# A change to a kernel

A Trainium2 kernel in Tile for eight cores. Each change is traced through the code before it is run; then its result is given, and at the end why.

## The inputs

From the reference program:

~~~python
D_MODEL = 1024
BATCH = 1
SEQ = 1024
DEPTH = 1
N_ATTN_HEADS = 8
HEAD_DIM = 64
ATTN_WIDTH = N_ATTN_HEADS * HEAD_DIM
N_CONV_GROUPS = 8
CONV_GROUP_DIM = 64
CONV_WIDTH = N_CONV_GROUPS * CONV_GROUP_DIM
CONV_KSIZE = 3
D_FF = 2816
Q_BLOCK = 128
N_SUBLAYERS = 3
N_MOD = 3
EPS = 1e-6
FFN_RES_WEIGHT = 0.5
MIX_IN_WIDTH = 3 * CONV_WIDTH + 3 * ATTN_WIDTH + 2 * D_MODEL
kernel_name = "hybrid_shortconv_stickbreaking_macaron_block"
_drawn_inputs = setup_float32
def setup_float32(seed: int = 0) -> dict:
    key = jax.random.key(0)
    ks = jax.random.split(key, 24)
    f32 = jnp.float32
    L, D = DEPTH, D_MODEL
    def nrm(k, shape, s):
        return jax.random.normal(k, shape, f32) * s
    return {
        "x": nrm(ks[0], (BATCH, SEQ, D), 1.0),
        "c": nrm(ks[1], (BATCH, D), 1.0),
        "w_ada": nrm(ks[2], (L, D, N_SUBLAYERS * N_MOD * D), 0.5 * D ** -0.5),
        "b_ada": nrm(ks[3], (L, N_SUBLAYERS * N_MOD * D), 0.02),
        "norm1_g": 1.0 + nrm(ks[4], (L, D), 0.02),
        "ffn1_w_gu": nrm(ks[5], (L, D, 2 * D_FF), D ** -0.5),
        "ffn1_w_down": nrm(ks[6], (L, D_FF, D), D_FF ** -0.5),
        "norm2_g": 1.0 + nrm(ks[7], (L, D), 0.02),
        "w_mix_in": nrm(ks[8], (L, D, MIX_IN_WIDTH), D ** -0.5),
        "b_merge": nrm(ks[9], (L, 2, D), 0.02),
        "conv_w": nrm(ks[10], (L, CONV_KSIZE, CONV_WIDTH), CONV_KSIZE ** -0.5),
        "w_conv_out": nrm(ks[11], (L, CONV_WIDTH, D), CONV_WIDTH ** -0.5),
        "w_attn_out": nrm(ks[12], (L, ATTN_WIDTH, D), ATTN_WIDTH ** -0.5),
        "w_out": nrm(ks[13], (L, D, D), D ** -0.5),
        "norm3_g": 1.0 + nrm(ks[14], (L, D), 0.02),
        "ffn2_w_gu": nrm(ks[15], (L, D, 2 * D_FF), D ** -0.5),
        "ffn2_w_down": nrm(ks[16], (L, D_FF, D), D_FF ** -0.5),
        "final_g": 1.0 + nrm(ks[17], (D,), 0.02),
    }
def setup_float32(seed=0):
    import zlib
    import numpy as np
    out = dict(_drawn_inputs(seed))
    spreads = {}
    factors = {'norm1_g': 8.0,
     'norm2_g': 7.217,
     'b_merge': 8.0,
     'norm3_g': 64.0,
     'final_g': 8.093,
     'w_attn_out': 3.04}
    for name, (base, spread) in spreads.items():
        noise = np.random.default_rng([zlib.crc32(name.encode()), seed]).standard_normal(out[name].shape)
        drawn = base * np.exp(spread * noise) if base else spread * noise
        out[name] = __import__('jax').numpy.asarray(drawn.astype(out[name].dtype))
    for name, factor in factors.items():
        out[name] = (out[name] * factor).astype(out[name].dtype)
    return out
def setup_inputs():
    return {k: jnp.asarray(v).astype(jnp.bfloat16) for k, v in setup_float32(0).items()}
~~~

## The kernel

This version passes the check below. Lines that stand in the diff are not repeated here, as marked.

~~~python
import concourse.bass as bass
import concourse.tile as tile
from concourse import mybir
BF = mybir.dt.bfloat16
F32 = mybir.dt.float32
ALU = mybir.AluOpType
AF = mybir.ActivationFunctionType
AX = mybir.AxisListType
GROUPS = [list(range(8))]
ALL = ("core_a", "core_b", "hbm")
P = 128
H = 64
EPS = 1e-6
HS = 2816 // 8
HT = ((0, 128), (128, 128), (256, 96))
NEG = -1.0e30
def input_shard_spec():
    return {
        "x": (None, ALL, None),
        "c": (None, ALL),
        "w_ada": (None, ALL, None),
        "ffn1_w_down": (None, ALL, None),
        "ffn2_w_down": (None, ALL, None),
    }
def kernel(tc, ins, outs):
    nc = tc.nc
    pid = nc.sync.partition_id()
    pidv = nc.vector.partition_id()
    paced = []
    def load(out, in_, depth=0, eng=None):
        i = (eng or nc.sync).dma_start(out=out, in_=in_)
        if depth:
            if len(paced) >= depth:
                tc.add_manual_dep(i.ins, paced[-depth].ins.name,
                                  mybir.DependencyInfo(mybir.DependencyClass.Sync, mybir.DependencyReason.DATA),
                                  reason="pace weight loads")
            paced.append(i)
        return i
    with (
        tc.sbuf_pool(name="wp", bufs=1) as wp,
        tc.sbuf_pool(name="ap", bufs=1) as ap,
# ... lines 42 to 47 stand in the diff
        def b2(name):
            return pa.tile([P, 1024], F32, name=name, tag="b2")
        craw = ap.tile([P, 1], BF, name="craw")
        load(craw[:], ins["c"][0, :].rearrange("(p o) -> p o", o=1))
        xr = ap.tile([P, 1024], BF, name="xr", tag="t0")
        load(xr[:], ins["x"][0, :, :])
        wada = wp.tile([P, 9216], BF, name="wada", tag="Wg")
        load(wada[:, 0:2048], ins["w_ada"][0, :, 0:2048])
        vec = ap.tile([P, P], BF, name="vec")
        load(vec[0:72, :], ins["b_ada"][0, :].rearrange("(j p) -> j p", p=P))
        for i, nm in enumerate(("norm1_g", "norm2_g", "norm3_g")):
            load(vec[72 + 8 * i:80 + 8 * i, :], ins[nm][0, :].rearrange("(j p) -> j p", p=P))
        load(vec[96:112, :], ins["b_merge"][0, :, :].rearrange("t (j p) -> (t j) p", p=P), eng=nc.gpsimd)
        load(vec[112:124, :], ins["conv_w"][0, :, :].rearrange("t (j p) -> (t j) p", p=P), eng=nc.gpsimd)
        fgr = ap.tile([8, P], BF, name="fgr")
        load(fgr[:], ins["final_g"][:].rearrange("(j p) -> j p", p=P), eng=nc.gpsimd)
        def load_gu(nm, tag, depth=0):
            w = wp.tile([P, 8, 2, HS], BF, name=nm + "_s", tag=tag)
            src = ins[nm][0, :, :].rearrange("(k p) (g n) -> p k g n", p=P, g=2)
            for k in range(8):
                load(w[:, k, :, :], src[:, k, :, bass.ds(pid * HS, HS)], depth)
            return w
        def load_dn(nm, tag, depth=0):
            w = wp.tile([P, 3, 1024], BF, name=nm + "_s", tag=tag)
            src = ins[nm][0, :, :]
            for t in range(2):
                load(w[:, t, :], src[t * P:(t + 1) * P, :], depth)
            load(w[0:96, 2, :], src[256:352, :], depth)
            return w
        D = 3
        wgu1 = load_gu("ffn1_w_gu", "wgu1")
        wd1 = load_dn("ffn1_w_down", "wd1", D)
        for i in range(2048, 9216, 1024):
            load(wada[:, i:i + 1024], ins["w_ada"][0, :, i:i + 1024], D)
        ident = ap.tile([P, P], BF, name="ident")
        nc.gpsimd.memset(ident[:], 0.0)
        nc.gpsimd.affine_select(out=ident[:], in_=ident[:], pattern=[[-1, P]], compare_op=ALU.not_equal,
                                fill=1.0, base=0, channel_multiplier=1)
        nhalf = ap.tile([P, 1], F32, name="nhalf")
        nc.vector.memset(nhalf[:], -0.5)
        epst = ap.tile([P, 1], F32, name="epst")
        nc.vector.memset(epst[:], EPS)
        ones = ap.tile([P, P], BF, name="ones")
        nc.vector.memset(ones[:], 1.0)
        neg1 = ap.tile([P, P], BF, name="neg1")
# ... lines 93 to 107 stand in the diff
            ps = b1("psada" + tag)
            for j in range(lo, hi):
                nc.tensor.matmul(ps[:, 2 * (j - lo):2 * (j - lo) + 2], lhsT=wada[:, j * P:(j + 1) * P], rhs=chl[:],
                                 start=True, stop=True)
            mine = ap.tile([P, n], F32, name="mine" + tag)
            nc.vector.tensor_reduce(mine[:], ps[:, 0:2 * n].rearrange("p (n t) -> p n t", t=2), AX.X, ALU.add)
            every = ap.tile([P, 8, n], F32, name="every" + tag)
            with tc.collective(replica_groups=GROUPS, shared_outs=[every[:]], sems=1, stream="ada" + tag) as cc:
# ... lines 116 to 122 stand in the diff
            gs = ap.tile([P, 8], F32, name="gs%d" % i)
            nc.vector.scalar_tensor_tensor(gs[:], in0=mod[:, 24 * i + 8:24 * i + 16], scalar=1.0,
                                           in1=vecT[:, 72 + 8 * i:80 + 8 * i], op0=ALU.add, op1=ALU.mult)
            return gs
        def gate_half(i):
# ... lines 128 to 135 stand in the diff
        ms = ap.tile([P, 1], F32, name="ms")
# ... lines 137 to 144 stand in the diff
            nc.tensor.transpose(pst[:, d * P:(d + 1) * P], xn[:, d * P:(d + 1) * P], ident[:])
        xnf = xnT[:].rearrange("p a b -> p (a b)")
        nc.vector.tensor_copy(xnf[:, 0:512], pst[:, 0:512])
        nc.scalar.copy(xnf[:, 512:1024], pst[:, 512:1024])
        xT = ap.tile([P, 8, P], BF, name="xT")
        pst2 = b1("pst2", [P, 1024], BF)
# ... lines 151 to 156 stand in the diff
                incs = []
                for i in range(chunks):
                    s = slice(i * m, (i + 1) * m)
                    incs.append(cc.remote_dma_broadcast_einops(
                        dst[:, n, s, :, :], src[:, s, n * H:(n + 1) * H], remote_sem=cc.sems[i],
                        repeat="R p k f -> S p k R f"))
                for i in range(chunks):
                    cc.wait_inc(cc.sems[i], incs[i], acquire=[dst[:, n, i * m:(i + 1) * m, :, :]])
# ... lines 165 to 171 stand in the diff
        scr = ap.tile([P, 1], F32, name="scr")
        def table(func, after):
            nc.scalar.activation(scr[0:after.shape[0], :], after, func, scale=0.0, bias=epst[0:after.shape[0], :])
        def rows(n):
# ... lines 176 to 188 stand in the diff
        def down(hT, wd, recv, n, name):
            with tc.collective(replica_groups=GROUPS, shared_outs=[recv[:, n, :, :, :]], sems=8, stream=name) as cc:
                incs = []
                for d in range(8):
                    pd = b1("pd")
                    for t, (h0, hn) in enumerate(HT):
                        nc.tensor.matmul(pd[:], lhsT=wd[0:hn, t, d * P:(d + 1) * P], rhs=hT[0:hn, t, n, :],
                                         start=t == 0, stop=t == 2)
                    part = sp.tile([P, 8, H], BF, name="part", tag="part", bufs=8)
                    pf = part[:].rearrange("p a b -> p (a b)")
                    nc.scalar.copy(pf, pd[:])
                    incs.append(cc.remote_dma_broadcast_einops(
# ... lines 201 to 216 stand in the diff
            nc.vector.tensor_tensor(t[:], h[:, :, rs], cols(gs[:], 8, f), ALU.mult)
            return t
        def inverse_rms(sq, inv, rs, after=None):
            f = rs.stop - rs.start
            pss = b1("pss")
            for d in range(8):
                nc.tensor.matmul(pss[:, 0:f], lhsT=ones[:], rhs=sq[:, d, :], start=d == 0, stop=d == 7)
            rt = sp.tile([P, H], F32, name="rt", tag="rt", bufs=2)
            nc.scalar.activation(rt[:, 0:f], pss[:, 0:f], AF.Sqrt, scale=1.0 / 1024, bias=epst[:])
            if after is not None:
                table(after, rt[:, 0:1])
            nc.vector.reciprocal(inv[:, rs], rt[:, 0:f])
        def modulated(n, t, inv, i, u, m=4):
            for c in range(0, 8, m):
                w = sp.tile([P, m, H], F32, name="mw", tag="ccs", bufs=2)
                nc.vector.tensor_tensor(w[:], t[:, c:c + m, :], inv[:, rows(n)].unsqueeze(1).broadcast_to([P, m, H]), ALU.mult)
                nc.vector.tensor_tensor(u[:, c:c + m, rows(n)], w[:], cols(mod[:, 24 * i + c:24 * i + c + m], m, H), ALU.add)
        h1 = ap.tile([P, 8, P], F32, name="h1", tag="hA")
        u2 = ap.tile([P, 8, P], BF, name="u2", tag="umod")
# ... lines 236 to 257 stand in the diff
            load(wcv[:, k, :], wmi[:, k, 0:1536], D)
        wqk = wp.tile([P, 8, 1024], BF, name="wqk", tag="Wqkv_a")
        for k in range(8):
            load(wqk[:, k, :], wmi[:, k, 1536:2560], D)
        wv = wp.tile([P, 8, 512], BF, name="wv", tag="Wqkv_b")
        for k in range(0, 8, 2):
            load(wv[:, k:k + 2, :], wmi[:, k:k + 2, 2560:3072], D)
        wgt = wp.tile([P, 8, 2048], BF, name="wgt", tag="Wg")
        for g in range(2):
            for k in range(8):
                load(wgt[:, k, g * 1024:(g + 1) * 1024], wmi[:, k, 3072 + g * 1024:4096 + g * 1024], D)
        woo = ap.tile([P, 2, 4, 1024], BF, name="woo", tag="A2")
        wco, wao = woo[:, 0, :, :], woo[:, 1, :, :]
        for w, nm in ((wco, "w_conv_out"), (wao, "w_attn_out")):
            src = ins[nm][0, :, :].rearrange("(k p) n -> p k n", p=P)
            for k in range(4):
                load(w[:, k, :], src[:, k, :], D)
        wout = [wp.tile([P, 4, 1024], BF, name="wout0", tag="wgu1"), wp.tile([P, 4, 1024], BF, name="wout1", tag="wd1")]
        src = ins["w_out"][0, :, :].rearrange("(k p) n -> p k n", p=P)
        for k in range(8):
# ... lines 278 to 336 stand in the diff
        vs = ap.tile([P, 8, 64], BF, name="vs")
        nc.vector.tensor_copy(vs[:].rearrange("p a b -> p (a b)"), pv[:])
        qt = ap.tile([P, 8, P], BF, name="qt", tag="t0")
        kt = ap.tile([P, 8, P], BF, name="kt", tag="t1")
        vh = ap.tile([P, 8, 64], BF, name="vh")
        with tc.collective(replica_groups=GROUPS, shared_outs=[qt[:], kt[:], vh[:]], sems=3, stream="qkv") as cc:
            incs = []
            for i, (dst, src) in enumerate(((kt, qks[:, 1, :, :, :]), (qt, qks[:, 0, :, :, :]), (vh, vs[:]))):
                s = src.rearrange("p c t f -> p (c t) f") if i < 2 else src
# ... lines 346 to 353 stand in the diff
        vv = ap.tile([P, 8, 2, 64], BF, name="vv")
        for i in range(2):
            nc.vector.tensor_copy(vv[:, :, i, :], vh[:])
        def banks(lo):
            return [(a, b) for a, b in ((lo, 512), (max(lo, 512), 1024)) if a < b]
        def segs(lo):
            return [(lo, lo + P)] + banks(lo + P)
        tris = ap.tile([P, 8192], BF, name="tris", tag="A4")
        spo = [sum(1024 - i * P for i in range(j)) - j * P for j in range(8)]
        sao = [4608 + sum(896 - i * P for i in range(j)) - (j + 1) * P for j in range(7)]
        att = wp.tile([P, 4608 + 4 * 1024], BF, name="att", tag="Wg")
        def spt(j, a, b):
            return tris[:, spo[j] + a:spo[j] + b]
        def sall(j, a, b):
# ... lines 368 to 373 stand in the diff
            for a, b in segs(lo):
                diag = a == lo
                nc.tensor.matmul(ps[:, a:b], lhsT=kz[:, lo:lo + P], rhs=qf[:, a:b], start=True, stop=not diag)
                if diag:
                    nc.tensor.matmul(ps[:, a:b], lhsT=ident[:], rhs=maskn[:], start=False, stop=True)
            spf = sp.tile([P, 1024], F32, name="spf", tag="spf", bufs=2)
            nc.scalar.activation(spf[:, lo:1024], ps[:, lo:1024], AF.Softplus, scale=0.125)
            nc.vector.scalar_tensor_tensor(dt(j, lo, 1024), in0=ps[:, lo:1024], scalar=0.125, in1=spf[:, lo:1024],
                                           op0=ALU.mult, op1=ALU.subtract)
            nc.gpsimd.tensor_copy(spt(j, lo, 1024), spf[:, lo:1024])
            if j > 0:
# ... lines 385 to 404 stand in the diff
                nc.tensor.matmul(ps[:, a:b], lhsT=ident[:], rhs=dt(j, a, b), start=True, stop=False)
                if a > lo:
                    nc.tensor.matmul(ps[:, a:b], lhsT=neg1[:], rhs=sall(j, a, b), start=False, stop=False)
# ... lines 408 to 429 stand in the diff
            t0 = sp.tile([P, P], F32, name="cv", tag="ccs", bufs=2)
            nc.vector.tensor_scalar(t0[:], vc[:, a, 0:P], vecT[:, 112 + a:113 + a], None, ALU.mult)
            for i in range(1, 3):
                nc.vector.scalar_tensor_tensor(t0[:], in0=vc[:, a, i:P + i], scalar=vecT[:, 112 + 4 * i + a:113 + 4 * i + a],
                                               in1=t0[:], op0=ALU.mult, op1=ALU.add)
            nc.vector.tensor_tensor(yc[:, a, :], cbs[:, a, :], t0[:], ALU.mult)
        def outproj(w, y, n, d0, name):
            ps = b1(name, [P, 4, H])
            for d in range(4):
                for k in range(4):
                    nc.tensor.matmul(ps[:, d, :], lhsT=w[:, k, (d0 + d) * P:(d0 + d + 1) * P], rhs=y[:, k, rows(n)],
                                     start=k == 0, stop=k == 3)
            return ps
# ... lines 443 to 451 stand in the diff
        u3a = wp.tile([P, 2, 8, 8, H], BF, name="u3a", tag="Wconv")
        mg = ap.tile([P, 8, P], BF, name="mg", tag="t1")
# ... lines 454 to 486 stand in the diff
        inv4 = ap.tile([P, P], F32, name="inv4")
        oT = ap.tile([P, 8, P], BF, name="oT", tag="t2")
        oall = [wp.tile([H, 8, 1024], BF, name="oall0", tag="Wg"), wp.tile([32, 8, 1024], BF, name="oall1", tag="Wconv"),
                wp.tile([32, 8, 1024], BF, name="oall2", tag="Wqkv_a")]
        outv = outs[0][0, :, :].rearrange("(r p) d -> p r d", p=P)
# ... lines 492 to 507 stand in the diff
            with tc.collective(replica_groups=GROUPS, shared_outs=[rv], sems=4, stream=name) as cc:
                incs = []
                for c in range(4):
                    pd = b1("pd")
                    for e in range(2):
                        d = 2 * c + e
                        for t, (h0, hn) in enumerate(HT):
                            nc.tensor.matmul(pd[:, e * 256:(e + 1) * 256], lhsT=wd2[0:hn, t, d * P:(d + 1) * P],
                                             rhs=hT2[0:hn, t, 1, :].rearrange("p (r f) -> p r f", f=H)[:, :, q * 32:(q + 1) * 32],
                                             start=t == 0, stop=t == 2)
                    part = sp.tile([P, 8, 2, 32], BF, name="part", tag="part", bufs=8)
                    nc.scalar.copy(part[:], pd[:].rearrange("p (e r f) -> p r e f", e=2, r=8))
                    incs.append(cc.remote_dma_broadcast_einops(
                        rv[:, c, :, :, :], part[:], remote_sem=cc.sems[c], rearrange="R p S e f -> S p R e f"))
                    between(c)
                for c in range(4):
                    cc.wait_inc(cc.sems[c], incs[c], acquire=[rv[:, c, :, :, :]])
            return rv
        def reduce4(q, rv, c, sq):
            ys = b1("ys", [P, 2, 32])
            rs = slice(H + q * 32, H + (q + 1) * 32)
            for r in range(8):
                nc.tensor.matmul(ys[:].rearrange("p a b -> p (a b)"), lhsT=ident[:], rhs=rv[:, c, r, :, :].rearrange("p e f -> p (e f)"),
                                 start=r == 0, stop=r == 7)
            for e in range(2):
                d = 2 * c + e
# ... lines 534 to 549 stand in the diff
        rb = down4(1, "d21b", lambda c: reduce4(0, ra, c, sq4[0]))
        for q, rv in ((0, ra), (1, rb)):
            rs = slice(H + q * 32, H + (q + 1) * 32)
            if q:
                for c in range(4):
# ... lines 555 to 558 stand in the diff
~~~

## The check

Each version is built for the chip and then run in the instruction-level simulator with its race detector on. The run must end, and the outputs must be finite and agree with the reference within bounds. A version can fail by a data race, a semaphore race, a deadlock, NaN or inf, wrong values, a read of memory that it has not written, or a refusal by the build. The simulator fills memory that was never written with NaN and refuses most reads of bytes that still belong to an earlier tile. Tile gives a tile its slot at its first write; tiles of one tag take their slots in the order in which the code first writes them, while other ready work may be reordered; a deadlock over slots is found when the kernel is built. The race detector takes semaphore waits and drains, with what follows from them, as order. Queue order serves between TensorE's matmuls and transposes, except in the row-tile case below; on another engine it does not order a compute instruction's write after an earlier compute instruction's read, whatever the distance. It also counts as data races, when nothing orders them, two engines on one PSUM bank and 32-partition quadrant, reads included; two matmuls from different row tiles of one tiling mode into one bank and quadrant; and two Pool instructions in which different Q7 cores both read or both write the same 16 partitions, the cores being counted from each operand's start partition. A wait on an engine's compute instruction covers its earlier compute instructions. Most reads of SBUF or PSUM bytes last written under another tensor's name are refused, padding included.

## Change 1, to the kernel above

~~~diff
--- before.py
+++ after.py
@@ -42,6 +42,7 @@
         tc.sbuf_pool(name="sp", bufs=3) as sp,
         tc.psum_pool(name="pb", bufs=4) as pb,
         tc.psum_pool(name="pa", bufs=2) as pa,
+        tc.manual_schedule(engines={mybir.EngineType.PE, mybir.EngineType.Activation, mybir.EngineType.DVE}),
     ):
         def b1(name, shape=None, dt=F32):
             return pb.tile(shape or [P, 512], dt, name=name, tag="b1")
@@ -93,15 +94,26 @@
         nc.vector.memset(neg1[:], -1.0)
         zer = ap.tile([P, P], BF, name="zer")
         nc.vector.memset(zer[:], 0.0)
+        hsel = ap.tile([P, 2], F32, name="hsel")
+        nc.vector.memset(hsel[:], 0.0)
+        nc.vector.memset(hsel[0:64, 0:1], 1.0)
+        nc.vector.memset(hsel[64:128, 1:2], 1.0)
+        hmask = ap.tile([P, 1], F32, name="hmask")
+        nc.vector.tensor_copy(hmask[:], hsel[:, bass.ds(pidv % 2, 1)])
+        halo = ap.tile([P, 9, 8], F32, name="halo")
+        nc.vector.memset(halo[:, 0, :], 0.0)
+        tri = ap.tile([P, P], BF, name="tri")
+        nc.gpsimd.affine_select(out=tri[:], in_=neg1[:], pattern=[[-1, P]], compare_op=ALU.is_gt,
+                                fill=0.0, base=0, channel_multiplier=1)
+        maskn = ap.tile([P, P], BF, name="maskn")
+        nc.gpsimd.affine_select(out=maskn[:], in_=zer[:], pattern=[[1, P]], compare_op=ALU.is_gt,
+                                fill=NEG, base=0, channel_multiplier=-1)
         cact = ap.tile([P, 1], F32, name="cact")
         nc.scalar.activation(cact[:], craw[:], AF.Silu)
         chl = ap.tile([P, 2], BF, name="chl")
         nc.vector.tensor_copy(chl[:, 0:1], cact[:])
         nc.vector.tensor_tensor(chl[:, 1:2], cact[:], chl[:, 0:1], ALU.subtract)
-        psv = b1("psv", [P, P], BF)
-        nc.tensor.transpose(psv[:, 0:124], vec[0:124, :], ident[0:124, 0:124])
         vecT = ap.tile([P, 124], F32, name="vecT")
-        nc.vector.tensor_copy(vecT[:], psv[:, 0:124])
         mod = ap.tile([P, 72], F32, name="mod")
         def ada(lo, hi, tag):
             n = hi - lo
@@ -116,7 +128,9 @@
                 (recv,) = cc.sems
                 inc = cc.remote_dma_broadcast_einops(every[:], mine[:], remote_sem=recv, repeat="R p f -> S p R f")
                 cc.wait_inc(recv, inc, acquire=[every[:]])
-            red = ap.tile([P, n], F32, name="red" + tag)
+            return lo, hi, every
+        def ada_sum(lo, hi, every):
+            red = ap.tile([P, hi - lo], F32, name="red%d" % lo)
             nc.vector.tensor_reduce(red[:], every[:].rearrange("p r f -> p f r"), AX.X, ALU.add)
             nc.vector.tensor_tensor(mod[:, lo:hi], red[:], vecT[:, lo:hi], ALU.add)
         def gscale(i):
@@ -128,8 +142,6 @@
             gh = ap.tile([P, 8], F32, name="gh%d" % i)
             nc.vector.tensor_scalar(gh[:], mod[:, 24 * i + 16:24 * i + 24], 0.5, None, ALU.mult)
             return gh
-        ada(0, 16, "a")
-        gs1 = gscale(0)
         junk = sp.tile([P, 1024], BF, name="junk", tag="w2", bufs=2)
         ssq = ap.tile([P, 1], F32, name="ssq")
         nc.scalar.activation(junk[:], xr[:], AF.Square, accum_out=ssq[:])
@@ -137,8 +149,12 @@
         nc.vector.tensor_scalar(ms[:], ssq[:], 1.0 / 1024, EPS, ALU.mult, ALU.add)
         inv1 = ap.tile([P, 1], F32, name="inv1")
         nc.gpsimd.tensor_tensor(inv1[:], ms[:], nhalf[:], ALU.pow)
+        ada_a = ada(0, 16, "a")
+        psv = b1("psv", [P, P], BF)
+        nc.tensor.transpose(psv[:, 0:124], vec[0:124, :], ident[0:124, 0:124])
         xn = ap.tile([P, 1024], BF, name="xn", tag="t1")
         nc.vector.tensor_scalar(xn[:], xr[:], inv1[:, 0:1], None, ALU.mult)
+        nc.vector.tensor_copy(vecT[:], psv[:, 0:124])
         xnT = ap.tile([P, 8, P], BF, name="xnT", tag="t2")
         pst = b1("pst", [P, 1024], BF)
         for d in range(8):
@@ -151,6 +167,12 @@
         for d in range(8):
             nc.tensor.transpose(pst2[:, d * P:(d + 1) * P], xr[:, d * P:(d + 1) * P], ident[:])
         nc.scalar.copy(xT[:].rearrange("p a b -> p (a b)"), pst2[:])
+        psf = b1("psf", [P, 8], BF)
+        nc.tensor.transpose(psf[:], fgr[:], ident[0:8, 0:8])
+        ada_sum(*ada_a)
+        gs1 = gscale(0)
+        fgT = ap.tile([P, 8], F32, name="fgT")
+        nc.vector.tensor_copy(fgT[:], psf[:])
         def gather(src, dst, n, chunks, name):
             m = 8 // chunks
             with tc.collective(replica_groups=GROUPS, shared_outs=[dst[:, n, :, :, :]], sems=chunks, stream=name) as cc:
@@ -165,7 +187,7 @@
         xna = ap.tile([P, 2, 8, 8, H], BF, name="xna", tag="A2")
         for n in range(2):
             gather(xnT, xna, n, 4, "xg%d" % n)
-        for n in range(2):
+        def mod1(n):
             for k in range(8):
                 v = xna[:, n, k, :, :].rearrange("p r f -> p (r f)")
                 nc.vector.tensor_scalar(v, v, gs1[:, k:k + 1], mod[:, k:k + 1], ALU.mult, ALU.add)
@@ -176,13 +198,15 @@
             return slice(n * H, (n + 1) * H)
         def cols(v, m, f):
             return v.unsqueeze(2).broadcast_to([P, m, f])
-        def gate_up(u, wgu, hT, n, t):
+        def gate_up(u, wgu, hT, n, t, hook=None):
             h0, hn = HT[t]
             pg, pu = b1("pg"), b1("pu")
             for g, ps in ((0, pg), (1, pu)):
                 for k in range(8):
                     nc.tensor.matmul(ps[0:hn, :], lhsT=wgu[:, k, g, h0:h0 + hn],
                                      rhs=u[:, n, k, :, :].rearrange("p r f -> p (r f)"), start=k == 0, stop=k == 7)
+                if g == 0 and hook is not None:
+                    hook()
             sg = sp.tile([P, 512], F32, name="sg", tag="spf", bufs=2)
             nc.scalar.activation(sg[0:hn, :], pg[0:hn, :], AF.Silu)
             nc.vector.tensor_tensor(hT[0:hn, t, n, :], pu[0:hn, :], sg[0:hn, :], ALU.mult)
@@ -201,16 +225,16 @@
                         recv[:, n, d, :, :], part[:], remote_sem=cc.sems[d], rearrange="R p S f -> S p R f"))
                 for d in range(8):
                     cc.wait_inc(cc.sems[d], incs[d], acquire=[recv[:, n, d, :, :]])
-        def residual(n, recv, h, hprev, gh):
-            sq = sp.tile([P, 8, H], BF, name="sq", tag="sq", bufs=2)
-            for d in range(8):
+        def residual(n, recv, h, hprev, gh, sq, ds):
+            for d in ds:
                 ysum = sp.tile([P, H], F32, name="ysum", tag="ysum", bufs=2)
                 nc.vector.tensor_reduce(ysum[:], recv[:, n, d, :, :].rearrange("p r f -> p f r"), AX.X, ALU.add)
                 nc.vector.scalar_tensor_tensor(h[:, d, rows(n)], in0=ysum[:], scalar=gh[:, d:d + 1],
                                                in1=hprev[:, d, rows(n)], op0=ALU.mult, op1=ALU.add)
                 if d % 2:
                     nc.scalar.activation(sq[:, d - 1:d + 1, :], h[:, d - 1:d + 1, rows(n)], AF.Square)
-            return sq
+        def new_sq():
+            return sp.tile([P, 8, H], BF, name="sq", tag="sq", bufs=2)
         def scaled(h, gs, rs):
             f = rs.stop - rs.start
             t = sp.tile([P, 8, f], F32, name="hn", tag="w2", bufs=2)
@@ -236,22 +260,26 @@
         inv2 = ap.tile([P, P], F32, name="inv2")
         hT1 = ap.tile([P, 3, 2, 512], BF, name="hT1", tag="hT")
         recv1 = ap.tile([P, 2, 8, 8, H], BF, name="recv1", tag="A4")
-        for t in range(3):
+        mod1(0)
+        for t in range(2):
             gate_up(xna, wgu1, hT1, 0, t)
-        ada(16, 72, "b")
+        mod1(1)
+        gate_up(xna, wgu1, hT1, 0, 2)
+        ada_b = ada(16, 72, "b")
+        down(hT1, wd1, recv1, 0, "d10")
+        gate_up(xna, wgu1, hT1, 1, 0)
+        ada_sum(*ada_b)
         gh1, gh2, gh3 = gate_half(0), gate_half(1), gate_half(2)
         gs2, gs3 = gscale(1), gscale(2)
-        down(hT1, wd1, recv1, 0, "d10")
-        sq = residual(0, recv1, h1, xT, gh1)
-        gate_up(xna, wgu1, hT1, 1, 0)
+        sq = new_sq()
+        residual(0, recv1, h1, xT, gh1, sq, range(0, 4))
+        gate_up(xna, wgu1, hT1, 1, 1)
+        residual(0, recv1, h1, xT, gh1, sq, range(4, 8))
         hs = scaled(h1, gs2, rows(0))
-        inverse_rms(sq, inv2, rows(0), AF.Silu)
+        gate_up(xna, wgu1, hT1, 1, 2)
+        inverse_rms(sq, inv2, rows(0))
         modulated(0, hs, inv2, 1, u2)
-        gate_up(xna, wgu1, hT1, 1, 1)
-        gate_up(xna, wgu1, hT1, 1, 2)
-        table(AF.Sqrt, hT1[0:96, 2, 1, 0:1])
         down(hT1, wd1, recv1, 1, "d11")
-        sq = residual(1, recv1, h1, xT, gh1)
         wmi = ins["w_mix_in"][0, :, :].rearrange("(k p) n -> p k n", p=P)
         wcv = wp.tile([P, 8, 1536], BF, name="wcv", tag="Wconv")
         for k in range(8):
@@ -278,59 +306,62 @@
             load(wout[k // 4][:, k % 4, :], src[:, k, :], D)
         wgu2 = load_gu("ffn2_w_gu", "Wqkv_a", D)
         wd2 = load_dn("ffn2_w_down", "Wqkv_b", D)
-        tri = ap.tile([P, P], BF, name="tri")
-        nc.gpsimd.affine_select(out=tri[:], in_=neg1[:], pattern=[[-1, P]], compare_op=ALU.is_gt,
-                                fill=0.0, base=0, channel_multiplier=1)
-        maskn = ap.tile([P, P], BF, name="maskn")
-        nc.gpsimd.affine_select(out=maskn[:], in_=zer[:], pattern=[[1, P]], compare_op=ALU.is_gt,
-                                fill=NEG, base=0, channel_multiplier=-1)
-        psf = b1("psf", [P, 8], BF)
-        nc.tensor.transpose(psf[:], fgr[:], ident[0:8, 0:8])
-        fgT = ap.tile([P, 8], F32, name="fgT")
-        nc.vector.tensor_copy(fgT[:], psf[:])
-        hsel = ap.tile([P, 2], F32, name="hsel")
-        nc.vector.memset(hsel[:], 0.0)
-        nc.vector.memset(hsel[0:64, 0:1], 1.0)
-        nc.vector.memset(hsel[64:128, 1:2], 1.0)
-        hmask = ap.tile([P, 1], F32, name="hmask")
-        nc.vector.tensor_copy(hmask[:], hsel[:, bass.ds(pidv % 2, 1)])
-        def mixin(ps, w, c0, cnt, n, bias=None):
-            for c in range(cnt):
-                if bias is not None:
-                    nc.tensor.matmul(ps[:, c, :], lhsT=vec[0:124, :],
-                                     rhs=ident[0:124, bias + c:bias + c + 1].broadcast_to([124, H]), start=True, stop=False)
-                for k in range(8):
-                    nc.tensor.matmul(ps[:, c, :], lhsT=w[:, k, c0 + c * P:c0 + (c + 1) * P],
-                                     rhs=u2[:, k, rows(n)], start=bias is None and k == 0, stop=k == 7)
-            return ps
+        def column(ps, w, c0, c, n, bias=None):
+            if bias is not None:
+                nc.tensor.matmul(ps[:, c, :], lhsT=vec[0:124, :],
+                                 rhs=ident[0:124, bias + c:bias + c + 1].broadcast_to([124, H]), start=True, stop=False)
+            for k in range(8):
+                nc.tensor.matmul(ps[:, c, :], lhsT=w[:, k, c0 + c * P:c0 + (c + 1) * P],
+                                 rhs=u2[:, k, rows(n)], start=bias is None and k == 0, stop=k == 7)
         vc = ap.tile([P, 4, P + 2], F32, name="vc")
         cbs = ap.tile([P, 4, P], F32, name="cbs")
         def conv_in(n):
-            pcc = mixin(b1("pcc", [P, 8, H]), wcv, 512, 8, n)
+            pcc = b1("pcc", [P, 8, H])
+            for c in range(8):
+                column(pcc, wcv, 512, c, n)
             ccs = sp.tile([P, 4, H], F32, name="ccs", tag="ccs", bufs=2)
             nc.scalar.copy(ccs[:], pcc[:, 0:4, :])
-            nc.vector.tensor_tensor(vc[:, :, 2 + n * H:2 + (n + 1) * H], pcc[:, 4:8, :], ccs[:], ALU.mult)
-            pcb = mixin(b1("pcb", [P, 4, H]), wcv, 0, 4, n)
+            pcb = b1("pcb", [P, 4, H])
+            for c in range(4):
+                column(pcb, wcv, 0, c, n)
             nc.scalar.copy(cbs[:, :, rows(n)], pcb[:])
+            return lambda: nc.vector.tensor_tensor(vc[:, :, 2 + n * H:2 + (n + 1) * H], pcc[:, 4:8, :], ccs[:], ALU.mult)
         th = ap.tile([P, 16, P], F32, name="th")
-        def gates(n):
-            pgt = b2("pgt").rearrange("p (c f) -> p c f", f=H)
+        def gate_steps(n):
             for g in range(2):
-                mixin(pgt[:, g * 8:(g + 1) * 8, :], wgt, g * 1024, 8, n, bias=96 + 8 * g)
-            return nc.scalar.activation(th[:, :, rows(n)], pgt, AF.Tanh, scale=0.5)
+                pgt = b1("pgt", [P, 8, H])
+                for c in range(8):
+                    column(pgt, wgt, g * 1024, c, n, bias=96 + 8 * g)
+                    if c == 7:
+                        nc.scalar.copy(th[:, 8 * g:8 * g + 8, rows(n)], pgt[:])
+                    yield
+        def gate_tanh(n):
+            nc.scalar.activation(th[:, :, rows(n)], th[:, :, rows(n)], AF.Tanh, scale=0.5)
         qks = ap.tile([P, 2, 4, 2, P], BF, name="qks", tag="hB")
         def qk_in(n):
-            pqk = mixin(b1("pqk", [P, 8, H]), wqk, 0, 8, n)
+            pqk = b1("pqk", [P, 8, H])
             v = pqk[:].rearrange("p (g c) f -> p g c f", g=2)
-            nc.scalar.copy(qks[:, :, :, 0, rows(n)], v)
-            nc.vector.tensor_copy(qks[:, :, :, 1, rows(n)], v)
-        conv_in(0)
-        qk_in(0)
+            for g in (1, 0):
+                for c in range(4):
+                    column(pqk, wqk, 0, 4 * g + c, n)
+                yield
+            for t in range(2):
+                nc.scalar.copy(qks[:, 1, :, t, rows(n)], v[:, 1, :, :])
+                nc.vector.tensor_copy(qks[:, 0, :, t, rows(n)], v[:, 0, :, :])
+            yield
+        vc0 = conv_in(0)
+        qk0 = qk_in(0)
+        next(qk0)
+        sq = new_sq()
+        residual(1, recv1, h1, xT, gh1, sq, range(8))
         hs = scaled(h1, gs2, rows(1))
-        inverse_rms(sq, inv2, rows(1), AF.Tanh)
+        vc0()
+        inverse_rms(sq, inv2, rows(1), AF.Softplus)
+        next(qk0)
         modulated(1, hs, inv2, 1, u2)
-        gates(0)
-        qk_in(1)
+        next(qk0)
+        for _ in qk_in(1):
+            pass
         pv = b1("pv")
         for k in range(8):
             nc.tensor.matmul(pv[:], lhsT=u2[:, k, :], rhs=wv[:, k, :], start=k == 0, stop=k == 7)
@@ -346,8 +377,13 @@
                 incs.append(cc.remote_dma_broadcast_einops(dst[:], s, remote_sem=cc.sems[i], rearrange="R p S f -> S p R f"))
             for i, dst in enumerate((kt, qt, vh)):
                 cc.wait_inc(cc.sems[i], incs[i], acquire=[dst[:]])
-        gates(1)
-        table(AF.Softplus, th[:, 0, H:H + 1])
+        conv_in(1)()
+        hal = ap.tile([P, 4, 2], F32, name="hal")
+        nc.vector.tensor_copy(hal[:], vc[:, :, P:P + 2])
+        with tc.collective(replica_groups=GROUPS, shared_outs=[halo[:, 1:9, :]], sems=1, stream="halo") as cc:
+            i0 = cc.remote_dma_broadcast_einops(halo[:, 1:9, :], hal[:].rearrange("p a b -> p (a b)"),
+                                                remote_sem=cc.sems[0], repeat="R p f -> S p R f")
+            cc.wait_inc(cc.sems[0], i0, acquire=[halo[:, 1:9, :]])
         qf = qt[:].rearrange("p r f -> p (r f)")
         kz = ap.tile([P, 1024], BF, name="kz", tag="t2")
         nc.vector.tensor_scalar(kz[:], kt[:].rearrange("p r f -> p (r f)"), hmask[:, 0:1], None, ALU.mult)
@@ -368,6 +404,7 @@
             return tris[:, sao[j] + a:sao[j] + b]
         def dt(j, a, b):
             return att[:, spo[j] + a:spo[j] + b]
+        fill = (x for n in range(2) for x in gate_steps(n))
         for j in range(7, -1, -1):
             lo = j * P
             ps = b2("pz")
@@ -385,20 +422,15 @@
                 nc.vector.tensor_copy(sall(j - 1, lo, lo + P), spt(j, lo, lo + P))
                 if j < 7:
                     nc.vector.tensor_tensor(sall(j - 1, lo + P, 1024), sall(j, lo + P, 1024), spt(j, lo + P, 1024), ALU.add)
+            for _ in range((0, 1, 2, 3, 4, 4, 5, 5)[7 - j]):
+                next(fill, None)
         table(AF.Exp, spf[:, 0:1])
-        conv_in(1)
-        hal = ap.tile([P, 4, 2], F32, name="hal")
-        nc.vector.tensor_copy(hal[:], vc[:, :, P:P + 2])
-        halo = ap.tile([P, 9, 8], F32, name="halo")
-        nc.vector.memset(halo[:, 0, :], 0.0)
-        with tc.collective(replica_groups=GROUPS, shared_outs=[halo[:, 1:9, :]], sems=1, stream="halo") as cc:
-            i0 = cc.remote_dma_broadcast_einops(halo[:, 1:9, :], hal[:].rearrange("p a b -> p (a b)"),
-                                                remote_sem=cc.sems[0], repeat="R p f -> S p R f")
-            cc.wait_inc(cc.sems[0], i0, acquire=[halo[:, 1:9, :]])
+        for _ in fill:
+            pass
         po = [b1("po0"), b1("po1")]
         for n in range(2):
             nc.tensor.matmul(po[n][:], lhsT=zer[:], rhs=qf[:, n * 512:(n + 1) * 512], start=True, stop=False)
-        for j in range(7, -1, -1):
+        def exponent(j):
             lo = j * P
             ps = b2("pe")
             for a, b in segs(lo):
@@ -408,22 +440,19 @@
                 nc.tensor.matmul(ps[:, a:b], lhsT=tri[:], rhs=spt(j, a, b), start=False, stop=True)
             at = att[:, 4608 + (j % 4) * 1024:5632 + (j % 4) * 1024]
             nc.scalar.activation(at[:, lo:1024], ps[:, lo:1024], AF.Exp)
-            for a, b in banks(lo):
+            return at
+        def weighted(j, at):
+            for a, b in banks(j * P):
                 n = a // 512
                 nc.tensor.matmul(po[n][:, a - n * 512:b - n * 512], lhsT=vv[:, j, :, :].rearrange("p a b -> p (a b)"),
                                  rhs=at[:, a:b], start=False, stop=j == 0)
-        os_ = ap.tile([P, 8, P], BF, name="os_", tag="t2")
-        of = os_[:].rearrange("p a b -> p (a b)")
-        nc.scalar.copy(of[:, 0:512], po[0][:])
-        nc.vector.tensor_copy(of[:, 512:1024], po[1][:])
-        og = ap.tile([P, 8, P], BF, name="og", tag="t0")
-        with tc.collective(replica_groups=GROUPS, shared_outs=[og[:]], sems=1, stream="og") as cc:
-            i0 = cc.remote_dma_broadcast_einops(og[:], os_[:], remote_sem=cc.sems[0], rearrange="R p S f -> S p R f")
-            cc.wait_inc(cc.sems[0], i0, acquire=[og[:]])
-        og2 = ap.tile([P, 4, P], BF, name="og2")
-        ogv = og[:].rearrange("p (a t) f -> p a t f", t=2)
-        nc.vector.tensor_copy(og2[0:64, :, :], ogv[0:64, :, 0, :])
-        nc.vector.tensor_copy(og2[64:128, :, :], ogv[64:128, :, 1, :])
+        at = exponent(7)
+        for j in range(6, -1, -1):
+            nxt = exponent(j)
+            if j in (5, 3):
+                gate_tanh((5 - j) // 2)
+            weighted(j + 1, at)
+            at = nxt
         nc.vector.tensor_copy(vc[:, :, 0:2], halo[:, bass.ds(pidv, 1), :].rearrange("p o (a b) -> p (o a) b", a=4))
         yc = ap.tile([P, 4, P], BF, name="yc")
         for a in range(4):
@@ -443,9 +472,24 @@
         def gated(g, d0, ps, n):
             t = th[:, 8 * g + d0:8 * g + d0 + 4, rows(n)]
             nc.vector.scalar_tensor_tensor(t, in0=t, scalar=1.0, in1=ps[:], op0=ALU.add, op1=ALU.mult)
-        for n in range(2):
+        def conv_out(n):
             for d0 in (0, 4):
                 gated(0, d0, outproj(wco, yc, n, d0, "pya"), n)
+        weighted(0, at)
+        os_ = ap.tile([P, 8, P], BF, name="os_", tag="t2")
+        of = os_[:].rearrange("p a b -> p (a b)")
+        nc.scalar.copy(of[:, 0:512], po[0][:])
+        nc.vector.tensor_copy(of[:, 512:1024], po[1][:])
+        og = ap.tile([P, 8, P], BF, name="og", tag="t0")
+        with tc.collective(replica_groups=GROUPS, shared_outs=[og[:]], sems=1, stream="og") as cc:
+            i0 = cc.remote_dma_broadcast_einops(og[:], os_[:], remote_sem=cc.sems[0], rearrange="R p S f -> S p R f")
+            cc.wait_inc(cc.sems[0], i0, acquire=[og[:]])
+        og2 = ap.tile([P, 4, P], BF, name="og2")
+        ogv = og[:].rearrange("p (a t) f -> p a t f", t=2)
+        conv_out(0)
+        nc.vector.tensor_copy(og2[0:64, :, :], ogv[0:64, :, 0, :])
+        nc.vector.tensor_copy(og2[64:128, :, :], ogv[64:128, :, 1, :])
+        conv_out(1)
         h2 = ap.tile([P, 8, P], F32, name="h2", tag="hB")
         inv3 = ap.tile([P, P], F32, name="inv3")
         u3 = ap.tile([P, 8, P], BF, name="u3", tag="t0")
@@ -454,33 +498,35 @@
         def merged(n, d0):
             gated(1, d0, outproj(wao, og2, n, d0, "pyb"), n)
             nc.vector.tensor_tensor(mg[:, d0:d0 + 4, rows(n)], th[:, d0:d0 + 4, rows(n)], th[:, 8 + d0:12 + d0, rows(n)], ALU.add)
-        def mixed(n, d0, sq):
+        hs = [sp.tile([P, 8, H], F32, name="hn", tag="w2", bufs=2) for n in range(2)]
+        sqs = [new_sq() for n in range(2)]
+        def mixed(n, d0):
             pw = b1("pw", [P, 4, H])
             for d in range(d0, d0 + 4):
                 for k in range(8):
                     nc.tensor.matmul(pw[:, d - d0, :], lhsT=wout[k // 4][:, k % 4, d * P:(d + 1) * P],
                                      rhs=mg[:, k, rows(n)], start=k == 0, stop=k == 7)
-            w = sp.tile([P, 4, H], F32, name="rw", tag="ccs", bufs=2)
-            nc.vector.tensor_tensor(w[:], pw[:], cols(gh2[:, d0:d0 + 4], 4, H), ALU.mult)
-            nc.vector.tensor_tensor(h2[:, d0:d0 + 4, rows(n)], w[:], h1[:, d0:d0 + 4, rows(n)], ALU.add)
-            nc.scalar.activation(sq[:, d0:d0 + 4, :], h2[:, d0:d0 + 4, rows(n)], AF.Square)
+            def rest():
+                w = sp.tile([P, 4, H], F32, name="rw", tag="ccs", bufs=2)
+                hd = h2[:, d0:d0 + 4, rows(n)]
+                nc.vector.tensor_tensor(w[:], pw[:], cols(gh2[:, d0:d0 + 4], 4, H), ALU.mult)
+                nc.vector.tensor_tensor(hd, w[:], h1[:, d0:d0 + 4, rows(n)], ALU.add)
+                nc.scalar.activation(sqs[n][:, d0:d0 + 4, :], hd, AF.Square)
+                nc.vector.tensor_tensor(hs[n][:, d0:d0 + 4, :], hd, cols(gs3[:, d0:d0 + 4], 4, H), ALU.mult)
+            return rest
         for n in range(2):
             for d0 in (0, 4):
                 merged(n, d0)
         table(AF.Sqrt, mg[:, 0, 0:1])
-        sqs = [sp.tile([P, 8, H], BF, name="sq", tag="sq", bufs=2) for n in range(2)]
-        mixed(0, 0, sqs[0])
-        mixed(0, 4, sqs[0])
-        hs = scaled(h2, gs3, rows(0))
-        mixed(1, 0, sqs[1])
+        mixed(0, 0)()
+        mixed(0, 4)()
+        r0 = mixed(1, 0)
         inverse_rms(sqs[0], inv3, rows(0))
-        modulated(0, hs, inv3, 2, u3)
+        r1 = mixed(1, 4)
+        modulated(0, hs[0], inv3, 2, u3)
         gather(u3, u3a, 0, 4, "ug0")
-        mixed(1, 4, sqs[1])
-        hs = scaled(h2, gs3, rows(1))
-        inverse_rms(sqs[1], inv3, rows(1), AF.Silu)
-        modulated(1, hs, inv3, 2, u3)
-        gather(u3, u3a, 1, 4, "ug1")
+        r0()
+        r1()
         hT2 = ap.tile([P, 3, 2, 512], BF, name="hT2", tag="hT")
         recv2 = ap.tile([P, 2, 8, 8, H], BF, name="recv2", tag="A4")
         h3 = ap.tile([P, 8, P], F32, name="h3", tag="hA")
@@ -492,16 +538,18 @@
         def write_out(i, hf, rs):
             f = rs.stop - rs.start
             nc.vector.tensor_tensor(oT[:, :, rs], hf[:], inv4[:, rs].unsqueeze(1).broadcast_to([P, 8, f]), ALU.mult)
-            pt = b1("pt", [P, 1024], BF)
-            for d in range(8):
-                nc.tensor.transpose(pt[0:f, d * P:(d + 1) * P], oT[:, d, rs], ident[:])
-            orow = sp.tile([H, 1024], BF, name="orow", tag="w2", bufs=2)
-            nc.vector.tensor_copy(orow[0:f, 0:512], pt[0:f, 0:512])
-            nc.scalar.copy(orow[0:f, 512:1024], pt[0:f, 512:1024])
-            with tc.collective(replica_groups=GROUPS, shared_outs=[oall[i][:]], sems=1, stream="out%d" % i) as cc:
-                i0 = cc.remote_dma_broadcast_einops(oall[i][:], orow[0:f, :], remote_sem=cc.sems[0], repeat="R p f -> S p R f")
-                cc.wait_inc(cc.sems[0], i0, acquire=[oall[i][:]])
-            nc.sync.dma_start(out=outv[rs], in_=oall[i][:])
+            def send():
+                pt = b1("pt", [P, 1024], BF)
+                for d in range(8):
+                    nc.tensor.transpose(pt[0:f, d * P:(d + 1) * P], oT[:, d, rs], ident[:])
+                orow = sp.tile([H, 1024], BF, name="orow", tag="w2", bufs=2)
+                nc.vector.tensor_copy(orow[0:f, 0:512], pt[0:f, 0:512])
+                nc.scalar.copy(orow[0:f, 512:1024], pt[0:f, 512:1024])
+                with tc.collective(replica_groups=GROUPS, shared_outs=[oall[i][:]], sems=1, stream="out%d" % i) as cc:
+                    i0 = cc.remote_dma_broadcast_einops(oall[i][:], orow[0:f, :], remote_sem=cc.sems[0], repeat="R p f -> S p R f")
+                    cc.wait_inc(cc.sems[0], i0, acquire=[oall[i][:]])
+                nc.sync.dma_start(out=outv[rs], in_=oall[i][:])
+            return send
         def down4(q, name, between):
             rv = recv2[:, 1, :, :, :].rearrange("p d r f -> p (d r f)")[:, q * 2048:(q + 1) * 2048]
             rv = rv.rearrange("p (c r e f) -> p c r e f", c=4, r=8, e=2)
@@ -534,16 +582,23 @@
                 nc.vector.scalar_tensor_tensor(h3[:, d, rs], in0=ys[:, e, :], scalar=gh3[:, d:d + 1],
                                                in1=h2[:, d, rs], op0=ALU.mult, op1=ALU.add)
             nc.scalar.activation(sq[:, 2 * c:2 * c + 2, :], h3[:, 2 * c:2 * c + 2, rs], AF.Square)
-        for t in range(3):
-            gate_up(u3a, wgu2, hT2, 0, t)
+        def norm3_rest():
+            inverse_rms(sqs[1], inv3, rows(1), AF.Silu)
+            modulated(1, hs[1], inv3, 2, u3)
+            gather(u3, u3a, 1, 4, "ug1")
+        gate_up(u3a, wgu2, hT2, 0, 0, norm3_rest)
+        gate_up(u3a, wgu2, hT2, 0, 1)
+        gate_up(u3a, wgu2, hT2, 0, 2)
         down(hT2, wd2, recv2, 0, "d20")
-        sq = residual(0, recv2, h3, h2, gh3)
+        sq = new_sq()
+        residual(0, recv2, h3, h2, gh3, sq, range(0, 4))
         gate_up(u3a, wgu2, hT2, 1, 0)
+        residual(0, recv2, h3, h2, gh3, sq, range(4, 8))
         hf = scaled(h3, fgT, rows(0))
+        gate_up(u3a, wgu2, hT2, 1, 1)
         inverse_rms(sq, inv4, rows(0), AF.Silu)
-        gate_up(u3a, wgu2, hT2, 1, 1)
-        write_out(0, hf, rows(0))
-        gate_up(u3a, wgu2, hT2, 1, 2)
+        emit0 = write_out(0, hf, rows(0))
+        gate_up(u3a, wgu2, hT2, 1, 2, emit0)
         table(AF.Sqrt, hT2[0:96, 2, 1, 0:1])
         sq4 = [sp.tile([P, 8, 32], BF, name="sq4", tag="sq", bufs=2) for q in range(2)]
         ra = down4(0, "d21a", lambda c: None)
@@ -555,4 +610,4 @@
                     reduce4(1, rb, c, sq4[1])
             hf = scaled(h3, fgT, rs)
             inverse_rms(sq4[q], inv4, rs)
-            write_out(1 + q, hf, rs)
+            write_out(1 + q, hf, rs)()
~~~

### Trace

1. The hunks in order.
 - Context: `tc.manual_schedule` for PE, Activation and DVE is added.
 - Constants: `hsel`, `hmask`, `halo` row 0, `tri` and `maskn` are moved up; `vecT` copy is moved down.
 - `ada` is split into a send and `ada_sum` (`mod`, `red`).
 - `psf`/`fgT` are moved up; `mod1(n)` becomes a function.
 - `gate_up` gets a `hook` after the `pg` matmuls (tag b1).
 - `residual` takes `sq` and a range; `new_sq` (tag sq, 2 buffers).
 - The first FFN is re-ordered around `ada_b`.
 - `mixin` becomes `column`; `conv_in` returns its last multiply; `gates` becomes the generator `gate_steps` (b1 `pgt`, `wgt`, `th`) plus `gate_tanh`; `qk_in` becomes a generator.
 - `conv_in(1)` and the halo collective move before attention.
 - The `pz` loop (tag b2) draws from `fill`; the exponent loop is pipelined by one.
 - `os_`/`og` move after `conv_out`'s definition; `mixed` returns `rest`; `hs` is two tiles of tag w2.
 - `write_out` returns `send`; the second FFN uses hooks.

2. Constants. `tri` reads `neg1` and `maskn` reads `zer`, both memset above. `hmask` reads `hsel` after its three memsets, and `halo[:, 0, :]` is memset before the DVE copy at `bass.ds(pidv, 1)`. Rows 1 to 8 come from the collective. Each name has its writer first.

3. `vecT`: does anything read it before the moved copy? `ada` now ends at `return lo, hi, every`; the add with `vecT[:, lo:hi]` is in `ada_sum`, called after `nc.vector.tensor_copy(vecT[:], psv[:, 0:124])`. `gscale(0)` follows too. `mod1(0)` reads `gs1` and `mod[:, 0:8]`, written by then. The question closes on that order.

4. `ada_b` writes `mod[:, 16:72]` in `ada_sum(*ada_b)`. `gate_half` and `gscale(1)`, `gscale(2)` come directly after, and `residual(0, ..., gh1, ...)` after those. `mod1(1)` stands before `gate_up(xna, wgu1, hT1, 1, 0)`, which reads row half 1. Sound.

5. Small tags. `ccs` has 2 buffers: `conv_in(0)` holds one until `vc0()`, and `modulated(1, ...)` takes its `mw` tiles after that call. `sq`: the rows-0 tile is last read by `inverse_rms` before the second `new_sq` is needed. b1 has 4: around `inverse_rms` for rows 1 are `pcc`, `pcb`, `pqk` and `pss`, four at most, with `pcb` already copied out. With `r0` and `r1` pending, `pw`, `pss`, `pw` make three. These fit.

6. The `pz` loop with `fill`. How many steps? `gate_steps` yields 16 per n, 32 in all. The table `(0, 1, 2, 3, 4, 4, 5, 5)` sums to 24, so 8 remain for `for _ in fill` after `table(AF.Exp, ...)`. Each step issues `column(pgt, wgt, ...)`, nine matmuls with the bias, and step 8 of each group copies to `th`. So `wgt` is last read only after the whole `pz` loop.

7. Which slot does `wgt` hold? `wgt = wp.tile([P, 8, 2048], BF, name="wgt", tag="Wg")`, and the pool is `tc.sbuf_pool(name="wp", bufs=1)`. The attention tile is `att = wp.tile([P, 4608 + 4 * 1024], BF, name="att", tag="Wg")`: the same tag, with one slot. Neither line is altered by the diff. Before the change, `gates(0)` and `gates(1)` both preceded the loop, so `wgt` was finished with when `att` was first written.

8. Where is `att` first written? `dt(j, a, b)` returns `att[:, spo[j] + a:...]`, and the DVE `scalar_tensor_tensor(dt(j, lo, 1024), in0=ps[:, lo:1024], ...)` writes it at j = 7, the first trip. It needs the Wg slot, so it waits for the release of `wgt`, and that waits for all 32 gate steps.

9. Can PE run the gate steps meanwhile? First trip, j = 7: PE writes `pz` in b2 slot 0, ACT softplus reads it, DVE's `dt(7)` waits for Wg; fill steps 0. Trip j = 6: `pz` in b2 slot 1; then one fill step. Trip j = 5: `ps = b2("pz")` needs one of the two slots of `pa` (`bufs=2`), and slot 1 is held by the j = 6 `pz`, whose reader `dt(6)` stands behind `dt(7)` on DVE. Slot 0 is read by the waiting `dt(7)` (`in0=ps`), so it is not free either. The manual schedule names PE, so the remaining 31 gate steps stand behind the j = 5 score matmuls in its written order.

10. The cycle: j = 5 `pz` matmul waits for b2 slot 0; slot 0 waits for `dt(7)` on DVE; `dt(7)` waits for the Wg slot; Wg waits for gate steps 2 to 32 on PE; these follow the j = 5 `pz` matmul. Could an omitted line break it? Lines 368 to 373 only precede the score matmuls, and no printed line frees `wgt` earlier or gives `att` another tag. If PE were free to reorder, gate steps could go ahead of j = 5, as `pgt` uses b1 and `th`; the new `manual_schedule` line takes that freedom away. At the last trip nothing changes, since it is never reached.

11. Remaining places. The exponent loop has `po0`, `po1` in two b1 slots, and `weighted(0, at)` carries `stop=j == 0`, so accumulation ends properly. At j = 6 `at` of 7 uses offset 3 of 4 and the next offset 2, so the pipelining by one does not overwrite. w2: `hf` follows the reads of `hs[0]`, and `orow` in `emit0` those of `hs[1]`, whose last reader is in `norm3_rest`. No further fault emerges.

12. Weighing: the found fault is a cycle over the single Wg slot, closed by PE's fixed order and the two b2 slots, present on every schedule that the code permits. It is met when slots are assigned at the build, before any simulated value could matter. The forecast is a deadlock found while the kernel is built.

Verdict before the run: it deadlocks (chance of passing: 4 in 100).

### Result

The version deadlocked.

~~~text
concourse.bass_interp.DeadlockException: Deadlock detected!
Tile og_1673 (needed by I-1675, InstRemoteDMABroadcastHostgenTriggerAnt from kernel.py::484) is waiting for a slot of tag 't0' of pool 'ap' (bufs=1); all of that tag's slots are held by qt_1064.
Tile att_1191 (needed by I-1197, InstTensorScalarPtr from kernel.py::418) is waiting for a slot of tag 'Wg' of pool 'wp' (bufs=1); all of that tag's slots are held by wgt_710.
Tile pz_1220 (needed by I-1221, InstMatmult from kernel.py::413) is waiting for a slot of tag 'b2' of pool 'pa' (bufs=2); all of that tag's slots are held by pz_1192, pz_1200.
If the tiles on a line above must be live at the same time, raise bufs= for their tag or give some of them another tag.
Core 0, ins I-1199, InstTensorCopy from kernel.py::422 deadlocked waiting for instruction I-1197, InstTensorScalarPtr from kernel.py::418 to start in instruction I-1199
Core 0, ins I-1206, InstTensorScalarPtr from kernel.py::418 deadlocked waiting for instruction I-1199, InstTensorCopy from kernel.py::422 to start in instruction I-1206
Core 0, ins I-1208, InstTensorCopy from kernel.py::422 deadlocked waiting for instruction I-1206, InstTensorScalarPtr from kernel.py::418 to start in instruction I-1208
Core 0, ins I-1209, InstTensorTensor from kernel.py::424 deadlocked waiting for instruction I-1199, InstTensorCopy from kernel.py::422 to complete in instruction I-1209
Core 0, ins I-1209, InstTensorTensor from kernel.py::424 deadlocked waiting for instruction I-1208, InstTensorCopy from kernel.py::422 to start in instruction I-1209
Core 0, ins I-1222, InstMatmult from kernel.py::415 deadlocked waiting for instruction I-1221, InstMatmult from kernel.py::413 to start in instruction I-1222
Core 0, ins I-1223, InstMatmult from kernel.py::413 deadlocked waiting for instruction I-1222, InstMatmult from kernel.py::415 to start in instruction I-1223
[cut]
~~~

## Trying a fix

Steps 7 to 10 found this cycle. The message shows it: `att_1191` waits for `Wg`, held by `wgt_710`; `pz_1220` waits for `b2`, held by `pz_1192` and `pz_1200`. `og_1673` waits behind both. `att` needs a slot already free: `Wconv`, after `conv_in(1)`.

~~~diff
--- before.py
+++ after.py
@@ -398,5 +398,5 @@
         spo = [sum(1024 - i * P for i in range(j)) - j * P for j in range(8)]
         sao = [4608 + sum(896 - i * P for i in range(j)) - (j + 1) * P for j in range(7)]
-        att = wp.tile([P, 4608 + 4 * 1024], BF, name="att", tag="Wg")
+        att = wp.tile([P, 4608 + 4 * 1024], BF, name="att", tag="Wconv")
         def spt(j, a, b):
             return tris[:, spo[j] + a:spo[j] + b]
~~~

`wcv` has its last read in `conv_in(1)`, before the `pz` loop, so `att` no longer waits for gate steps. It needs 17408 bytes per partition, within the 24576 of `wcv`, so the pool does not grow. `u3a` takes the slot only after `weighted(0, at)`. The risk is a fault hidden in the later hooks or in left-out lines; their tags `w2`, `sq`, `ccs` and `b1` count out in written order. Chance of passing: 88 in 100.

The patched version passed the check.

The run confirms that with `att` on `Wconv` the build orders every instruction and the check passes, which leaves no second fault for it to report; the patched version was not run on a chip. The patch cures the fault. The gate steps stay spread through the `pz` loop. In exchange, `att` now waits for the reads of `wcv` in `conv_in(1)`, and `u3a` for the last use of `att`; both already came in that written order.

## Why change 1 failed

The rule that decides it: tiles of one tag share `bufs` slots, and a slot is free again only after the last access to its tile. It comes from the kernel's pool lines and the message. In the kernel before the change, `gates(0)` and `gates(1)` both preceded the loop, so `wgt` had no reader left when `att` was first written, and no engine order could close a cycle over `Wg`.

On a chip. The build stops while the instructions are being ordered, so no program exists and nothing reaches a chip.

The trace in hindsight. Steps 7 to 10 decided it: the shared `Wg` tag, the first write of `att` at j = 7, the two b2 slots, and the 31 gate steps left on PE. The counts recount: 2 × 2 × 8 = 32 steps, a table sum of 24, 8 left over, nine matmuls per step, and `at` offsets 3 then 2.

Step 10 counted lines 368 to 373 as omitted, which is wrong and left the forecast unharmed: they stand in the diff, from the return of `sall` through `dt` and the loop head to `ps = b2("pz")`. Nothing in them frees `wgt`. Its remark that a freely reordered PE could go ahead was not run. The trace named no second fault, and the patched version passed.

To carry over. When a change spreads the last readers of a tile into a loop whose first trip writes another tile of the same one-slot tag, trace whether those readers can issue before the loop's other slots run out, above all with the engine order fixed by `tc.manual_schedule`.
